# A change to a kernel

A Trainium2 kernel in Tile. Each change is traced through the code before it is run; then its result is given, and at the end why.

## The inputs

From the reference program:

~~~python
D_MODEL = 1024
BATCH = 1
SEQ = 256
DEPTH = 2
GRID_W = 64
CTX_LEN = 256
N_MIXERS = 2
RET_HEADS = 4
RET_QK_DIM = D_MODEL // RET_HEADS
RET_V_DIM = 2 * D_MODEL // RET_HEADS
RET_CHUNK = 128
NAT_HEAD_DIM = 32
NAT_HEADS = D_MODEL // NAT_HEAD_DIM
NAT_WIN_ROWS = 8
NAT_WIN_COLS = 16
MLP_HIDDEN = 4 * D_MODEL
ROPE_BASE = 10000.0
LN_EPS = 1e-5
DN_ALPHA = (2.0 * DEPTH) ** 0.25
DN_BETA = (8.0 * DEPTH) ** -0.25
N_RET_LAYERS = (DEPTH + 1) // 2
N_NAT_LAYERS = DEPTH // 2
PLE_DIM = 256
D_FF = 2752
M_HEADS = 4
M_HEAD_DIM = 256
M_WIDTH = M_HEADS * M_HEAD_DIM
M_CHUNK = 64
CONV_K = 4
A_Q_HEADS = 16
A_KV_HEADS = 4
A_HEAD_DIM = 64
A_GROUP = A_Q_HEADS // A_KV_HEADS
A_WIDTH = A_Q_HEADS * A_HEAD_DIM
A_KV_WIDTH = A_KV_HEADS * A_HEAD_DIM
WINDOW = 128
A_BLOCK = 128
EPS = 1e-6
N_IN = 4 * M_WIDTH + 2 * M_HEADS + A_WIDTH + 2 * A_KV_WIDTH + 2 * D_MODEL
_drawn_inputs = setup_inputs
def setup_inputs(seed=0):
    out = dict(first_inputs(seed))
    for name, value in second_inputs(seed + 1).items():
        if name != "x":
            out[name + "_2"] = value
    return out
def setup_inputs(seed=0):
    import zlib
    import numpy as np
    out = dict(_drawn_inputs(seed))
    spreads = {}
    factors = {'ada_b': 3.061,
     'nat_rpb': 8.0,
     'ffn1_norm_2': 3.969,
     'mix_norm_2': 3.4,
     'm_conv_b_2': 52.312,
     'm_igate_b_2': 200.0,
     'm_out_norm_2': 5.407,
     'a_q_norm_2': 8.0,
     'a_k_norm_2': 8.0,
     'a_sinks_2': 39.318,
     'ffn2_norm_2': 4.056,
     'ple_norm_2': 36.355}
    for name, (base, spread) in spreads.items():
        noise = np.random.default_rng([zlib.crc32(name.encode()), seed]).standard_normal(out[name].shape)
        drawn = base * np.exp(spread * noise) if base else spread * noise
        out[name] = jnp.asarray(drawn.astype(out[name].dtype))
    for name, factor in factors.items():
        out[name] = (out[name] * factor).astype(out[name].dtype)
    return out
~~~

## The kernel

This version passes the check below. Parts that the changes do not touch are left out, as marked.

~~~python
from contextlib import ExitStack
import numpy as np
import concourse.bass as bass
import concourse.tile as tile
from concourse import mybir
F32 = mybir.dt.float32
F32R = mybir.dt.float32r
I32 = mybir.dt.int32
ACTF = mybir.ActivationFunctionType
ALU = mybir.AluOpType
AX = mybir.AxisListType
PSUM = bass.MemoryType.PSUM
P = 128
D = 1024
NK = 8
FF = 2752
# ... lines 17 to 23 stand in the diff
        self.ap, self.at = ap, 0
    def take(self, n):
        src = self.ap[self.at:self.at + P * n].rearrange("(p e) -> p e", p=P)
        self.at += P * n
        return src
class Kern:
    def __init__(self, ctx, tc, a):
        self.tc, self.nc, self.a = tc, tc.nc, a
        self.fixed = False
        pool = lambda n, **k: ctx.enter_context(tc.tile_pool(name=n, bufs=1, **k))
        self.cp = pool("cp")
        self.wp = pool("wp")
        self.ps = pool("ps", space=PSUM)
        self.dp = pool("dp", space=bass.MemoryType.DRAM)
        self.tin = pool("tin")
        self.phase = ctx.enter_context(ExitStack())
    def const(self, name, shape, src=None, tag=None):
        t = self.cp.tile(shape, F32, tag=tag or "c_" + name, name="c_" + name)
        self.nc.sync.dma_start(out=t, in_=self.a[name] if src is None else src)
        return t
    def S(self, tag, shape, dt=F32, name=None):
        name = name or tag
        return self.sb.tile(shape, dt, tag=tag, name=name, bufs=self.bufs[tag])
    def X(self, name, shape=None):
        return self.cp.tile(shape or [P, D], F32, tag="xc", name=name, bufs=3)
    def space(self, name, bufs):
        self.bufs = bufs
        self.phase.close()
        self.sb = self.phase.enter_context(self.tc.tile_pool(name=name, bufs=1, reuse_waits="tile"))
    def tiny(self, name, w=1, dt=F32, rows=P, bufs=None):
        if bufs:
            return self.tin.tile([rows, w], dt, tag="t_" + name, name="t_" + name, bufs=bufs)
        return self.tin.tile([rows, w], dt, tag="tiny", name="t_" + name, bufs=24)
    def acc(self, shape=None, tag="A"):
        return self.ps.tile(shape or [P, 512], F32, tag="ps" + tag, name="ps" + tag, bufs={"A": 4, "B": 2}[tag])
    def tp(self, shape=None):
        return self.ps.tile(shape or [P, 4, P], F32, tag="tp", name="tp", bufs=2)
    def rows(self, src, n=D, tag="s4"):
# ... lines 62 to 84 stand in the diff
        raw = self.wp.tile([P, 2048], F32, tag="raw", name="raw", bufs=2)
        nc.sync.dma_start(out=raw[:, :e], in_=st.take(e))
        parts = []
        nh = 2 if kts > 1 else 1
        h = e // nh
        for i in range(nh):
            hi = self.wp.tile([P, 1024], F32R, tag="hi", name="hi", bufs=5)
            lo = self.wp.tile([P, 1024], F32R, tag="lo", name="lo", bufs=5)
            self.split(hi[:, :h], lo[:, :h], raw[:, i * h:i * h + h])
            parts.append((hi, lo))
        kh = kts // nh
        def get(k):
            hi, lo = parts[k // kh]
# ... lines 98 to 103 stand in the diff
        self.mm(out, sh, mh, start, False)
        self.mm(out, sh, ml, False, False)
        self.mm(out, sl, mh, False, stop)
    def transpose(self, out, in_):
        self.pin(self.nc.tensor.transpose(out, in_, self.ident))
    def pin(self, ins):
        if self.fixed:
            self.tc.keep_in_program_order(ins)
    def rsqrt(self, v, nm, w=1, e=None):
        e = e or (self.nc.gpsimd if w == 1 else self.nc.vector)
        j = self.tiny(nm + "j", w, I32)
        e.tensor_scalar(out=j, in0=v.bitcast(I32), scalar1=-0.5, scalar2=float(0x5F3759DF), op0=ALU.mult, op1=ALU.add)
        y = j.bitcast(F32)
        h = self.tiny(nm + "h", w)
        e.tensor_scalar(out=h, in0=v, scalar1=-0.5, scalar2=None, op0=ALU.mult)
        for r in range(3):
            q = self.tiny(nm + "q", w)
            y2 = self.tiny(nm + "y", w)
# ... lines 122 to 130 left out
    def to_T(self, src, xh, xl, tt, ks):
        o = slice(tt * P, tt * P + P)
        for g in range(0, len(ks), 4):
# ... lines 134 to 136 left out
            for j in range(n):
                self.nc.tensor.transpose(ps[:, j, :], src[:, (g + j) * P:(g + j) * P + P], self.ident)
            self.split(xh[:, k[0]:k[0] + n, o], xl[:, k[0]:k[0] + n, o], ps[:, :n, :])
    def rms_T(self, h, gb, xh, xl, tt):
        nc = self.nc
        ss = self.tiny("ss", 2)
        for n in range(2):
            sq = self.S("s2", [P, 512], name="sq")
            nc.scalar.activation(out=sq, in_=h[:, n * 512:n * 512 + 512], func=ACTF.Square, accum_out=ss[:, n:n + 1])
        v = self.tiny("v")
        nc.gpsimd.tensor_scalar(out=v, in0=ss[:, 0:1], scalar1=1.0 / D, scalar2=1e-6, op0=ALU.mult, op1=ALU.add)
        nc.gpsimd.tensor_scalar(out=v, in0=ss[:, 1:2], scalar1=1.0 / D, scalar2=v, op0=ALU.mult, op1=ALU.add)
        r = self.rsqrt(v, "r")
        for n in range(2):
            o = slice(n * 512, n * 512 + 512)
# ... lines 152 to 163 stand in the diff
                ah, al = act(kk)
                wh, wl = pc(k)
# ... lines 166 to 180 stand in the diff
        c = slice(m * P, m * P + w)
        for k in range(NK):
            wh, wl = pc(k)
            self.mm3(ps, wh[:, c], wl[:, c], xh[:, k, ts], xl[:, k, ts], k == 0, k == NK - 1)
    def wm(self, ps, pc, n, xh, xl, tt, kts=NK, k0=0, kt=NK):
        o = slice(tt * P, tt * P + P)
        for k in range(kts):
            wh, wl = pc(k)
            self.mm3(ps, xh[:, k0 + k, o], xl[:, k0 + k, o], wh[:, :n], wl[:, :n], k0 + k == 0, k0 + k == kt - 1)
    def new_x(self, name="x"):
        tag = "s8" if "s8" in self.bufs else "u8"
        return tuple(self.S(tag, [P, NK, 256], F32R, name=name + x) for x in "hl")
    def ada_setup(self):
# ... lines 194 to 198 left out
        nc.scalar.activation(out=th, in_=c, func=ACTF.Tanh, scale=0.5)
        self.stt(th, th, 1.0, c, ALU.add, ALU.mult)
        self.ts(self.cst[:, :, 0:2], th, 0.5, ALU.mult)
    def ada_w(self, L, kind, c, tag="s8"):
        n = 4 if tag == "s8" else 2
        w = []
        for k in range(0, NK, n):
            t = self.S(tag, [P, n, 512], name="adaw")
            i = (kind * 2 + c) * 2 + k // 4
            src = self.a["ada_w"][L, i * P * 2048:(i + 1) * P * 2048].rearrange("(p k n) -> p k n", p=P, k=4)
            self.nc.sync.dma_start(out=t, in_=src[:, k % 4:k % 4 + n, :])
            w += [t[:, i, :] for i in range(n)]
        return w
    def ada(self, L, kind, c, out=None, w=None, tag="s4"):
        w = w or self.ada_w(L, kind, c, tag)
        ps = self.acc()
# ... lines 215 to 218 left out
        self.copy(s, ps)
        if kind not in (2, 5):
            p2 = self.acc([P, 4, 2], "B")
# ... lines 222 to 225 left out
        else:
            o = slice(c * 512, c * 512 + 512)
            b = self.rows(self.a["ada_b"][L, kind * D + c * 512:kind * D + c * 512 + 512], 512, "s2")
            for r in range(2 - L):
                p2 = self.acc(tag="B")
                self.mm(p2, self.selr[:, r, :], s)
                self.tt(out[:, r, o], p2, b, ALU.add)
    def ada_rows(self, L, kind, out, tag="s4"):
# ... lines 234 to 236 left out
    def fill(self, n=1):
        for _ in range(n):
            if self.work:
                self.work.pop(0)()
    def ln_pair(self, L, i, tag="s8"):
        t = self.S(tag, [P, 2, D], name="lnr")
# ... lines 243 to 245 left out
    def ln(self, t):
        nc = self.nc
        st = self.tiny("bst", 12)
        for n in range(2):
            nc.vector.bn_stats(out=st[:, n * 6:n * 6 + 6], in_=t[:, n * 512:n * 512 + 512])
        mv = self.tiny("bmv", 2)
        nc.vector.bn_aggr(out=mv, in_=st.rearrange("p (n s) -> p n s", s=6))
        v = self.tiny("lv")
# ... lines 254 to 274 left out
    def fold(self, lnc, L, i, kind, r):
        g, b = lnc[:, L, i, 0, :], lnc[:, L, i, 1, :]
        mL = self.mod[L if kind else L + 1]
        sh, sc = mL[:, 3 * (kind > 0) + 0, :, r], mL[:, 3 * (kind > 0) + 1, :, r]
        G = self.tiny(f"G{r}", 8, bufs=1)
        B = self.tiny(f"B{r}", 8, bufs=1)
# ... lines 281 to 287 left out
    def wm4(self, ps, pcs, n, hh, hl, o):
        for k in range(NK):
            wh, wl = pcs[k // 4](k % 4)
            self.mm3(ps, hh[k // 4][:, k % 4, o], hl[k // 4][:, k % 4, o], wh[:, :n], wl[:, :n], k == 0, k == NK - 1)
    def ws4(self, ps, pc, m, hh, hl, o):
        c = slice(m * P, m * P + P)
        for k in range(NK):
            wh, wl = pc(k)
            self.mm3(ps, wh[:, c], wl[:, c], hh[k // 4][:, k % 4, o], hl[k // 4][:, k % 4, o], k == 0, k == NK - 1)
    def decays(self):
# ... lines 298 to 304 left out
        def pair(p):
            out = self.S("s8", [P, 2, 2, 512], name="dec")
            for i in range(2):
                f, b = lg[:, 2 * p + i:2 * p + i + 1], lg[:, 4 + 2 * p + i:5 + 2 * p + i]
                d = out[:, i]
                near, far = d[:, :, 0:256], d[:, :, 256:512]
# ... lines 311 to 322 left out
    def retention(self, x_in):
        nc, a = self.nc, self.a
        hh, hl = self.new_T(512, "rT")
        st, so = Stream(a["ret_in"]), Stream(a["ret_o"])
# ... lines 327 to 348 left out
        acc = [self.X("acc") for _ in range(2)] + self.res
        def project():
            qk = []
            for i in range(2):
                pc = pre.pop(0) if pre else self.piece(st, NK, 256)
                ab = [self.acc() for _ in range(2)]
                for m in range(2):
                    self.ws4(ab[m], pc, m, hh, hl, slice(0, 512))
                t = self.S("s8", [P, 2, 2, 512], F32R, name="rqk")
                for m in range(2):
                    self.split(t[:, 0, m, 0:256], t[:, 1, m, 0:256], ab[m][:, 0:256])
                A, B = ab[0][:, 256:512], ab[1][:, 256:512]
                v = self.S("s2", [P, 2, 256], name="rot")
                w = self.S("s1", [P, 256], name="rotw")
                self.tt(v[:, 0], A, cs[:, 0], ALU.mult)
                self.tt(w, B, cs[:, 1], ALU.mult)
                self.tt(v[:, 0], v[:, 0], w, ALU.subtract)
                w = self.S("s1", [P, 256], name="rotw")
                self.tt(v[:, 1], B, cs[:, 0], ALU.mult)
                self.tt(w, A, cs[:, 1], ALU.mult)
                self.tt(v[:, 1], v[:, 1], w, ALU.add)
                self.split(t[:, 0, :, 256:512], t[:, 1, :, 256:512], v)
                qk.append(t)
            return qk
        def project_v():
            pcs = [self.piece(st, 4, 512) for _ in range(2)]
# ... lines 375 to 381 left out
        def scores(q, k, d):
            pt = []
            for kt in range(4):
                lo = 0 if kt < 2 else 256
                n = 512 - lo
                ps = self.acc(tag="B")
                for m in range(2):
                    ko = slice(kt * P, kt * P + P)
                    self.mm3(ps[:, :n], k[:, 0, m, ko], k[:, 1, m, ko], q[:, 0, m, lo:], q[:, 1, m, lo:], m == 0, m == 1)
                val = self.S("s2", [P, 512], name="rpv")
                self.stt(val[:, :n], ps[:, :n], 1.0 / 16, d[:, kt % 2, 0:n], ALU.mult, ALU.mult)
                t = self.S("s4" if kt < 2 else "s2", [P, 2, n], F32R, name="rp")
                self.split(t[:, 0], t[:, 1], val[:, :n])
                pt.append((t, lo))
            return pt
        def project_g():
            pcs = [self.piece(st, 4, 512) for _ in range(2)]
# ... lines 399 to 407 left out
        def values(pt, vh, vl, sg):
            for pair in range(2):
                os_ = []
                mv = self.tiny("rmv", 4)
                for i in range(2):
                    tt = 2 * pair + i
                    ps = self.acc(tag="BA"[pair])
                    kts = range(2) if pair == 0 else range(4)
                    for n, kt in enumerate(kts):
                        t, lo = pt[kt]
                        o = slice(tt * P - lo, tt * P - lo + P)
                        self.mm3(ps, t[:, 0, o], t[:, 1, o], vh[:, kt], vl[:, kt], n == 0, n == len(kts) - 1)
                    bs = self.tiny("rbs", 6)
                    nc.vector.bn_stats(out=bs, in_=ps)
                    nc.vector.bn_aggr(out=mv[:, 2 * i:2 * i + 2], in_=bs)
                    os_.append(ps)
                m2 = mv.rearrange("p (i s) -> p i s", s=2)
                v = self.tiny("rv", 2)
                self.ts(v, m2[:, :, 1], 1e-5, ALU.add)
                r = self.rsqrt(v, "rn", 2)
                self.ts(r, r, 0.5, ALU.mult)
                self.stt(v, m2[:, :, 0], -1.0, r, ALU.mult, ALU.mult)
                for i in range(2):
                    y = self.S("s2", [P, 512], name="ry")
                    nc.scalar.activation(out=y, in_=os_[i], func=ACTF.Identity, scale=r[:, i:i + 1], bias=v[:, i:i + 1])
                    self.tt(sg[2 * pair + i], y, sg[2 * pair + i], ALU.mult)
        qk = project()
        decay = self.decays()
        dec = [decay(0)]
        self.work = self.ada_cols(0, (3, 4))
        for h in range(4):
# ... lines 439 to 444 left out
            pt = scores(*qk, dec[h // 2][:, h % 2])
            sg = project_g()
            if h == 0:
                dec.append(decay(1))
            if h < 3:
                self.fill()
            values(pt, vh, vl, sg)
            if h < 3:
                qk = project()
            else:
                g2 = self.S("s8", [P, 2, D], name="grow")
                self.work += self.ada_rows(0, 5, g2)
# ... lines 457 to 461 left out
            pcs = [self.piece(so, 4, 512) for _ in range(2)]
            order = [(tt, n) for n in range(2) for tt in range(4)] if h < 3 else [(tt, n) for tt in range(4) for n in range(2)]
            for tt, n in order:
# ... lines 465 to 467 left out
                for k in range(4):
                    wh, wl = pcs[n](k)
                    self.mm3(ps, yh[:, k, o], yl[:, k, o], wh, wl, k == 0, k == 3)
                if h == 0:
                    self.copy(acc[tt][:, c], ps)
# ... lines 473 to 490 left out
    def scaled_bias(self, pair):
        self.copy(pair[:, 1], pair[:, 1], ALPHA)
    def mlp0(self, acc, hh, hl, g2):
        nc, a = self.nc, self.a
        s1, s2 = Stream(a["mlp1_0"]), Stream(a["mlp2_0"])
        for qt in range(4):
            fh, fl = self.new_T(512, "f")
            for j in range(4):
                pc = self.piece(s1, NK, 256)
                for m in range(2):
                    ps = self.acc()
                    self.ws4(ps, pc, m, hh, hl, slice(0, 512))
                    k = 2 * j + m
                    r = self.S("s2", [P, 512], name="relu")
                    nc.scalar.activation(out=r, in_=ps, func=ACTF.Relu)
                    self.tt(r, r, r, ALU.mult)
                    self.split(fh[k // 4][:, k % 4, :], fl[k // 4][:, k % 4, :], r)
                if j in (0, 2, 3):
                    self.fill()
            for n in range(2):
                c = slice(n * 512, n * 512 + 512)
                pcs = [self.piece(s2, 4, 512) for _ in range(2)]
                for tt in range(4):
                    ps = self.acc()
                    self.wm4(ps, pcs, 512, fh, fl, slice(tt * P, tt * P + P))
                    t = self.S("s2", [P, 512], name="yt")
                    self.tt(t, ps, g2[:, int(tt < 2), c], ALU.mult)
# ... lines 518 to 547 stand in the diff
            k3 = lambda t: t.rearrange("p (r c) -> p r c", c=64)
            w3 = lambda t, b: t[:, 416 * b:416 * b + 160].rearrange("p (r c) -> p r c", c=40)
            for i, o in enumerate((slice(256, 512), slice(0, 256), slice(256, 512))):
# ... lines 551 to 563 stand in the diff
                else:
                    for b in range(2):
                        self.split(w3(x0, b), w3(x1, b), k3(ps)[:, :, 24 * b:24 * b + 40])
                    bounces[m] = self.dp.tile([2, P, 832], F32, tag="bounce", name="bounce", bufs=3)
                    nc.sync.dma_start(out=bounces[m].rearrange("x p n -> p x n"), in_=x.bitcast(F32))
                yield
        def stack(m):
            src = bounces.pop(m).rearrange("x (h d) n -> x d h n", d=32)
            stacks[m] = self.S("st", [96, 4, 832], F32R, name="nst")
            sf = stacks[m].bitcast(F32)
            nc.sync.dma_start(out=sf[0:32, :, 0:576], in_=src[0, :, :, 0:576])
# ... lines 575 to 622 stand in the diff
            for j in range(2):
                for hd in range(2):
                    g = 32 * (2 * h2 + hd)
                    c = slice(P * m + g, P * m + g + 32)
                    self.mm(po[g:g + 32, :], vc[:, j, c], pts[hd][:, 1, 2 * j:2 * j + 2, :].rearrange("p b q -> p (b q)"), j == 0, False)
            for b in range(2):
                for j in range(2):
                    for hd in range(2):
                        g = 32 * (2 * h2 + hd)
# ... lines 632 to 677 stand in the diff
        hid = [self.new_x("f1") for _ in range(4)]
        for j in range(16):
            pc = self.piece(s1, NK, 256)
            fh, fl = hid[j // 4]
            k0 = 2 * j % 8
            if j == 0:
                for tt in range(2):
                    ps = self.acc([P, 256])
                    o = slice(tt * P, tt * P + P)
                    for k in range(NK):
                        wh, wl = pc(k)
                        self.mm3(ps, xh[k // 4][:, k % 4, o], xl[k // 4][:, k % 4, o], wh, wl, k == 0, k == NK - 1)
                    r = self.S("s1", [P, 256], name="relu1")
                    nc.scalar.activation(out=r, in_=ps, func=ACTF.Relu)
# ... lines 692 to 695 left out
            for m in range(2):
                self.ws4(ps[:, m, :], pc, m, xh, xl, slice(0, 256))
            r = self.S("s2", [P, 2, 256], name="relu")
            nc.scalar.activation(out=r, in_=ps, func=ACTF.Relu)
            self.tt(r, r, r, ALU.mult)
            self.split(fh[:, k0:k0 + 2, :], fl[:, k0:k0 + 2, :], r)
        def done(tt, n, ps):
# ... lines 703 to 706 left out
        self.gemm_tok(Stream(a["mlp2_1"]), 32, lambda k: (hid[k // 8][0][:, k % 8], hid[k // 8][1][:, k % 8]), lambda k: P, done)
    def first(self):
# ... lines 709 to 712 left out
        self.res = [self.cp.tile([P, D], F32, name=f"res{i}") for i in range(2)]
        x_in = [a["ctx"][0:P], a["ctx"][P:256], a["x"][0:P], a["x"][P:256]]
        acc, g2 = self.retention(x_in)
        lnc = self.lnc
        hh, hl = self.new_T(512, "mT")
# ... lines 718 to 720 left out
        for tt in range(4):
            self.ln(acc[tt])
            self.mod_T(acc[tt], *GB[int(tt < 2)], hh, hl, slice(tt * P, tt * P + P))
        for tt in range(4):
            self.res_rows(acc[tt], pair)
        g1 = self.X("g1")
        self.work += self.ada_cols(1, (0, 1, 3, 4)) + self.ada_rows(1, 2, g1.rearrange("p (r n) -> p r n", r=1))
        self.mlp0(acc, hh, hl, g2)
        self.fill(len(self.work))
        self.space("l1", NAT)
        hh, hl = self.new_T(512, "nT")
        pair = self.ln_pair(0, 1, "u8")
        self.scaled_bias(pair)
        GB = [self.fold(lnc, 0, 1, 0, r) for r in range(2)]
        for tt in range(4):
            self.ln(acc[tt])
            self.mod_T(acc[tt], *GB[int(tt < 2)], hh, hl, slice(tt * P, tt * P + P))
        acc = acc[2:]
        for t in acc:
            self.res_rows(t, pair)
        self.nat(acc, hh, hl, g1)
        self.space("l2", MIX)
        x = self.new_x("pT")
        hh, hl = ([t[:, 0:4, :], t[:, 4:8, :]] for t in x)
        pair = self.ln_pair(1, 0)
        self.scaled_bias(pair)
        G, B = self.fold(lnc, 1, 0, 1, 0)
        for tt in range(2):
# ... lines 749 to 751 left out
        self.work = self.ada_rows(1, 5, g2, "s8")
# ... lines 753 to 765 left out
    def ffn(self, h, norm, wgu, wd):
# ... lines 767 to 769 left out
        for tt in range(2):
            self.rms_T(h[tt], gb, xh, xl, tt)
        hid = [self.new_x(f"hid{i}") for i in range(3)]
        st, sd = Stream(wgu), Stream(wd)
        def act(k):
            th, tl = hid[k // 8]
            return th[:, k % 8, :], tl[:, k % 8, :]
        for j in range(11):
            n = min(256, FF - j * 256)
            hh, hl = hid[j // 4]
# ... lines 780 to 814 left out
        def done(tt, n, ps):
# ... lines 816 to 818 left out
    def mix(self, h, L):
# ... lines 820 to 823 left out
        for tt in range(2):
            self.rms_T(h[tt], gb, xh, xl, tt)
        st = Stream(a["w_in"][L])
# ... lines 827 to 839 left out
        for j in range(6):
            pc = self.piece(st, NK, 256)
# ... lines 842 to 870 left out
        nc.vector.reciprocal(out=z, in_=z)
# ... lines 872 to 887 left out
        for tt in range(2):
# ... lines 889 to 896 left out
        for tt in range(2):
# ... lines 898 to 910 left out
        for j in range(8):
            pc = self.piece(st, NK, 256)
# ... lines 913 to 928 left out
        units = {}
        def scores(p, n):
            nb = n + 1
            mx = self.tiny("mx", 8)
            sc = {}
# ... lines 934 to 945 left out
            nm = self.tiny("nm", 8)
# ... lines 947 to 961 left out
        def values(p, n):
            nb = n + 1
            sc = units.pop((p, n))
            pts = {}
            for kb in range(nb):
                for s in range(2):
                    ps = self.tp()
                    for g in range(4):
                        nc.tensor.transpose(ps[:, g, :], sc[g, s][:, sl(kb, P)], self.ident)
                    pt = self.S("s2", [P, 512], name="apt")
                    self.copy(pt, ps.rearrange("p g q -> p (g q)"))
                    pts[kb, s] = pt
            ops = self.acc()
            for kb in range(nb):
                for s in range(2):
                    self.mm(ops[64 * s:64 * s + 64, :], av[:, kb, sl(2 * p + s, 64)], pts[kb, s], kb == 0, kb == nb - 1)
            o3 = ops.rearrange("p (g q) -> p g q", g=4)
            self.split(ha[:, sl(p, 4), sl(n, P)], hal[:, sl(p, 4), sl(n, P)], o3)
# ... lines 980 to 984 left out
        def gate(dst, j):
            pc = self.piece(st, NK, 256)
# ... lines 987 to 990 left out
        def value(j):
            pc = self.piece(st, NK, 256)
# ... lines 993 to 1061 left out
        def done(tt, n, ps):
# ... lines 1063 to 1078 left out
    def ple(self, h, L, pj):
# ... lines 1080 to 1082 left out
        for tt in range(2):
            self.rms_T(h[tt], gb, xh, xl, tt)
        def done(tt, n, ps):
# ... lines 1086 to 1103 left out
    def run(self, out):
        h = self.first()
        self.second(h)
        for tt in range(2):
            self.nc.sync.dma_start(out=out[tt * P:tt * P + P], in_=h[tt])
def _pc(w, k0, kts, cols):
    return w[k0 * P:(k0 + kts) * P, cols].reshape(kts, P, -1).transpose(1, 0, 2).reshape(-1)
# ... lines 1111 to 1127 left out
def layout_second(x):
    f = {}
    L = 2
# ... lines 1131 to 1133 left out
    for b in ("ffn1", "ffn2"):
        f[b + "_gu"] = np.stack([_gu(x[b + "_w_gate_2"][i], x[b + "_w_up_2"][i]) for i in range(L)])
        f[b + "_d"] = np.stack([_down(x[b + "_w_down_2"][i]) for i in range(L)])
# ... lines 1137 to 1141 left out
    for i in range(L):
        w = x["w_in_2"][i]
        parts = _colsets(w, np.concatenate([o[5] + hc, r(6), r(7)]))
        parts += [_pc(w, 0, NK, np.concatenate([r(3), r(4)]))]
        parts += _colsets(w, r(0)) + _both(w, r(1), r(2)) + _both(w, r(8), r(9))
        win.append(_cat(parts))
    f["w_in"] = np.stack(win)
    f["conv"] = np.stack([np.concatenate([x["m_conv_w_2"][i], x["m_conv_b_2"][i][None]]).reshape(5, 16, P).transpose(2, 1, 0) for i in range(L)])
    f["gate_b"] = np.stack([np.stack([x["m_igate_b_2"][i], x["m_fgate_b_2"][i]], 1) for i in range(L)])
    f["a_gain"] = np.stack([np.stack([np.tile(x["a_q_norm_2"][i], 2), np.tile(x["a_k_norm_2"][i], 2)], 1) for i in range(L)])
    f["sinks"] = x["a_sinks_2"][:, heads]
    f["w_a"] = np.stack([_down(x["w_branch_a_2"][i][hc]) for i in range(L)])
    f["w_m"] = np.stack([_down(x["w_branch_m_2"][i]) for i in range(L)])
    f["w_out"] = np.stack([_down(x["w_out_2"][i]) for i in range(L)])
    f["ple_gate"] = np.stack([_down(x["ple_gate_w_2"][i]) for i in range(L)])
    f["ple_proj"] = np.stack([_down(x["ple_proj_w_2"][i]) for i in range(L)])
    f["pT"] = np.stack([x["p_2"][i, 0].T.reshape(2, P, 256).transpose(1, 0, 2) for i in range(L)])
    q, k = np.arange(P)[:, None], np.arange(256)[None]
    rel = P + q - k
    f["swa_mask"] = np.where((rel >= 0) & (rel < P), 0.0, NEG).astype(np.float32)
    f["tri"] = np.where(np.arange(P)[:, None] <= np.arange(P)[None], 0.0, NEG).astype(np.float32)
    f["sel4"] = np.repeat(np.eye(4, dtype=np.float32)[:, :, None], P, 2)
    f["ident"] = np.eye(P, dtype=np.float32)
    return f
def layout_first(x):
# ... lines 1167 to 1170 left out
    f["cT"] = np.stack([x["c"][0], x["c_ctx"]], 1).reshape(NK, P, 2).transpose(1, 0, 2)
    f["ada_w"] = np.stack([_cat([_pc(w, k, 4, slice(c, c + 512)) for c in range(0, 6 * D, 512) for k in (0, 4)]) for w in x["ada_w"]])
# ... lines 1173 to 1175 left out
    f["lnc"] = np.stack([x["ln_g"], x["ln_b"]], 2).reshape(2, 2, 2, NK, P).transpose(4, 0, 1, 2, 3)
    w = x["ret_w_in"][0]
    rot = np.concatenate([np.r_[0:64] + 128 * i + 64 * j for j in range(2) for i in range(2)])
    parts = []
    for h in range(4):
        parts += [_pc(w, 0, NK, o + 256 * h + rot) for o in (0, D)]
        for o in (2 * D, 4 * D):
            parts += [_pc(w, k, 4, slice(o + 512 * h, o + 512 * h + 512)) for k in (0, 4)]
    f["ret_in"] = _cat(parts)
    w = x["ret_w_o"][0]
    f["ret_o"] = _cat([_pc(w, 4 * h, 4, slice(n, n + 512)) for h in range(4) for n in (0, 512)])
    f["decay"] = x["ret_decay"][0].reshape(-1)
    t = np.arange(256)
    inv = (1.0 / (np.float32(10000.0) ** (np.arange(0, 128, 2, dtype=np.float32) / np.float32(128)))).astype(np.float32)
    ang = np.concatenate([(t // 64).astype(np.float32)[:, None] * inv, (t % 64).astype(np.float32)[:, None] * inv], 1).T
    f["rope"] = np.stack([np.cos(ang), np.sin(ang)], 1).astype(np.float32)
    j, i = np.arange(256)[:, None], np.arange(256)[None]
    both = [np.concatenate([np.maximum(i - j, 0), 256 + i - j], 1), np.concatenate([np.maximum(j - i, 0), 256 + j - i], 1)]
    f["dist"] = np.stack([t.reshape(2, P, 512) for t in both]).transpose(2, 0, 1, 3).astype(np.float32)
    s = np.zeros((P, 2), np.float32)
    for g in range(4):
        for r in range(2):
            s[32 * g + r, r] = 1
    f["selc"] = s
    f["selr"] = np.repeat(s[:, :, None], P, 2)
    w1, w2 = x["mlp_w1"], x["mlp_w2"]
    for i in range(2):
        f[f"mlp1_{i}"] = _cat([_pc(w1[i], 0, NK, slice(c, c + 256)) for c in range(0, 4 * D, 256)])
# ... lines 1204 to 1211 stand in the diff
    b, r, c, i, cc = np.ix_(range(2), range(4), range(32), range(4), range(40))
    q, k = 32 * b + c, 24 * b + cc
    start = np.clip(q - 8, 0, 48)
    inside = (k >= start) & (k < start + 16)
    loc = rpb[:, i - r + 7, np.clip(k - q + 15, 0, 30)]
    loc = np.where(np.broadcast_to(inside, (2, 4, 32, 4, 40))[None], loc, np.float32(NEG)).reshape(32, 2, P, 160)
    f["nat_bias"] = loc.reshape(16, 4, P, 160).transpose(0, 2, 1, 3)
    return f
_OUT = ((1, 256, 1024), "float32")
def kernel(**inputs):
    import concourse.bacc as _bacc
    from concourse.bass_utils import run_bass_kernel_spmd as _run
# ... lines 1224 to 1230 left out
    out = nc.dram_tensor("out_0_dram", (256, D), F32, kind="ExternalOutput").ap()
    with tile.TileContext(nc) as tc:
        with ExitStack() as ctx:
            Kern(ctx, tc, a).run(out)
    r = _run(nc, [arrays], core_ids=[0])
    return r.results[0]["out_0_dram"].reshape(1, 256, D)
~~~

## The check

Each version is built for the chip and then run in the instruction-level simulator with its race detector on. The run must end, and the outputs must be finite and agree with the reference within bounds. A version can fail by a data race, a semaphore race, a deadlock, NaN or inf, wrong values, a read of memory that it has not written, or a refusal by the build. The simulator fills memory that was never written with NaN and refuses most reads of bytes that still belong to an earlier tile. Tile gives a tile its slot at its first write; tiles of one tag take their slots in the order in which the code first writes them, while other ready work may be reordered; a deadlock over slots is found when the kernel is built. The race detector takes semaphore waits and drains, with what follows from them, as order. Queue order serves between TensorE's matmuls and transposes, except in the row-tile case below; on another engine it does not order a compute instruction's write after an earlier compute instruction's read, whatever the distance. It also counts as data races, when nothing orders them, two engines on one PSUM bank and 32-partition quadrant, reads included; two matmuls from different row tiles of one tiling mode into one bank and quadrant; and two Pool instructions in which different Q7 cores both read or both write the same 16 partitions, the cores being counted from each operand's start partition. A wait on an engine's compute instruction covers its earlier compute instructions. Most reads of SBUF or PSUM bytes last written under another tensor's name are refused, padding included.

## Change 1, to the kernel above

~~~diff
--- before.py
+++ after.py
@@ -17,7 +17,7 @@
 NEG = -1.0e30
 ALPHA = float(np.float32(4.0 ** 0.25))
 RET = {"s8": 12, "s4": 5, "s2": 9, "s1": 2}
-NAT = {"hT": 4, "vc": 1, "vw": 2, "st": 2, "u8": 2, "u6": 4, "nb": 3, "s2": 3}
+NAT = {"hT": 4, "vc": 1, "vw": 2, "st": 2, "u8": 2, "nx": 2, "sc": 4, "nb": 3, "s2": 3}
 MIX = {"s8": 13, "s4": 1, "s2": 9, "s1": 2}
 class Stream:
     def __init__(self, ap):
@@ -62,23 +62,27 @@
         t = self.S(tag, [P, n], name="row")
         self.nc.sync.dma_start(out=t, in_=src.partition_broadcast(P))
         return t
+    def act(self, out, in_, func, **k):
+        self.pin(self.nc.scalar.activation(out=out, in_=in_, func=func, **k))
     def copy(self, out, in_, scale=None):
         if scale is None:
-            self.nc.scalar.activation(out=out, in_=in_, func=ACTF.Copy)
+            self.act(out, in_, ACTF.Copy)
         else:
-            self.nc.scalar.activation(out=out, in_=in_, func=ACTF.Copy, scale=scale)
+            self.act(out, in_, ACTF.Copy, scale=scale)
     def tt(self, out, a, b, op):
-        return self.nc.vector.tensor_tensor(out=out, in0=a, in1=b, op=op)
+        self.pin(self.nc.vector.tensor_tensor(out=out, in0=a, in1=b, op=op))
     def ts(self, out, a, s1, op0, s2=None, op1=None):
         if s2 is None:
-            self.nc.vector.tensor_scalar(out=out, in0=a, scalar1=s1, scalar2=None, op0=op0)
+            self.pin(self.nc.vector.tensor_scalar(out=out, in0=a, scalar1=s1, scalar2=None, op0=op0))
         else:
-            self.nc.vector.tensor_scalar(out=out, in0=a, scalar1=s1, scalar2=s2, op0=op0, op1=op1)
+            self.pin(self.nc.vector.tensor_scalar(out=out, in0=a, scalar1=s1, scalar2=s2, op0=op0, op1=op1))
     def stt(self, out, a, s, b, op0, op1):
-        self.nc.vector.scalar_tensor_tensor(out=out, in0=a, scalar=s, in1=b, op0=op0, op1=op1)
+        self.pin(self.nc.vector.scalar_tensor_tensor(out=out, in0=a, scalar=s, in1=b, op0=op0, op1=op1))
+    def least(self, out, a, b, start, low):
+        self.pin(self.nc.vector.tensor_tensor_reduce(out=out, in0=a, in1=b, scale=-1.0, scalar=start, op0=ALU.add, op1=ALU.min, accum_out=low))
     def split(self, hi, lo, src):
         self.copy(hi, src)
-        return self.tt(lo, src, hi.bitcast(F32), ALU.subtract)
+        self.tt(lo, src, hi.bitcast(F32), ALU.subtract)
     def piece(self, st, kts, n):
         nc = self.nc
         e = kts * n
@@ -98,6 +102,24 @@
             o = (k % kh) * n
             return hi[:, o:o + n], lo[:, o:o + n]
         return get
+    def late_piece(self, st):
+        raw = self.wp.tile([P, 2048], F32, tag="raw", name="raw", bufs=2)
+        self.nc.sync.dma_start(out=raw, in_=st.take(2048))
+        parts = []
+        def step():
+            if step.at % 2 == 0:
+                parts.append([self.wp.tile([P, 1024], F32R, tag=t, name=t, bufs=5) for t in ("hi", "lo")])
+            hi, lo = parts[-1]
+            o = slice(512 * (step.at % 2), 512 * (step.at % 2) + 512)
+            self.split(hi[:, o], lo[:, o], raw[:, 512 * step.at:512 * step.at + 512])
+            step.at += 1
+            return step.at < 4
+        step.at = 0
+        def get(k, n):
+            hi, lo = parts[k * n // 1024]
+            o = k * n % 1024
+            return hi[:, o:o + n], lo[:, o:o + n]
+        return get, step
     def mm(self, out, lhsT, rhs, start=True, stop=True):
         self.pin(self.nc.tensor.matmul(out, lhsT, rhs, start=start, stop=stop))
     def mm3(self, out, sh, sl, mh, ml, start, stop):
@@ -152,12 +174,17 @@
             xn = self.S("s2", [P, 512], name="xn")
             self.stt(xn, h[:, o], r, gb[:, o], ALU.mult, ALU.mult)
             self.to_T(xn, xh, xl, tt, list(range(4 * n, 4 * n + 4)))
-    def gemm_tok(self, st, kt, act, kr, done, width=D):
+    def gemm_tok(self, *args, **k):
+        for _ in self.gemm_steps(*args, **k):
+            pass
+    def gemm_steps(self, st, kt, act, kr, done, width=D, early=()):
         nn = width // 512
-        pd = [[self.acc(tag=g) for _ in range(nn)] for g in "BA"]
+        pd = [[], []]
         npc = kt // 2
         def run(i, tt, pc):
             o = slice(tt * P, tt * P + P)
+            if i == 0:
+                pd[tt] = [self.acc(tag="BA"[tt]) for _ in range(nn)]
             for k in range(2):
                 kk = 2 * i + k
                 r = kr(kk)
@@ -166,15 +193,19 @@
                 for n in range(nn):
                     m = slice(n * 512, n * 512 + 512)
                     self.mm3(pd[tt][n], ah[:r, o], al[:r, o], wh[:r, m], wl[:r, m], kk == 0, kk == kt - 1)
+                    yield
         tail = min(2, npc)
-        for i in range(npc - tail):
+        for tt in range(2):
+            for i, pc in enumerate(early):
+                yield from run(i, tt, pc)
+        for i in range(len(early), npc - tail):
             pc = self.piece(st, 2, width)
             for tt in range(2):
-                run(i, tt, pc)
+                yield from run(i, tt, pc)
         last = [(i, self.piece(st, 2, width)) for i in range(npc - tail, npc)]
         for tt in range(2):
             for i, pc in last:
-                run(i, tt, pc)
+                yield from run(i, tt, pc)
             for n in range(nn):
                 done(tt, n, pd[tt][n])
     def ws(self, ps, pc, m, w, xh, xl, ts):
@@ -518,30 +549,35 @@
                     self.tt(acc[tt][:, c], acc[tt][:, c], t, ALU.add)
     def nat(self, acc, hh, hl, g1):
         nc, a = self.nc, self.a
-        st = Stream(a["nat_in"])
+        st, so = Stream(a["nat_in"]), Stream(a["nat_o"])
         vc = self.S("vc", [P, 2, D], name="nvc")
         vn = self.S("u8", [P, 2, D], name="nvl")
         vw = [self.S("vw", [80, 2, D], name="nvw") for _ in range(2)]
-        for n in range(2):
-            pcs = [self.piece(st, 4, 512) for _ in range(2)]
-            c = slice(n * 512, n * 512 + 512)
-            for tt in range(4):
-                ps = self.acc()
-                self.wm4(ps, pcs, 512, hh, hl, slice(tt * P, tt * P + P))
-                self.copy((vc if tt < 2 else vn)[:, tt % 2, c], ps)
-        for b in range(2):
-            for i in range(2):
-                nc.sync.dma_start(out=vw[b][40 * i:40 * i + 40, :, :], in_=vn[64 * i + 24 * b:64 * i + 24 * b + 40, :, :])
         self.zero = self.cp.tile([P, 256], F32, tag="k2", name="zero")
         nc.vector.memset(self.zero, 0.0)
+        sc32 = float(np.float32(32 ** -0.5))
+        pieces, bounces, stacks, pos, units, pts, stats, nbs = [], {}, {}, {}, {}, {}, {}, {}
+        def values_in(n):
+            pc = pieces.pop(0)[0]
+            c = slice(n * 256, n * 256 + 256)
+            for tt in range(4):
+                ps = self.acc([P, 256], "B")
+                o = slice(tt * P, tt * P + P)
+                for k in range(NK):
+                    wh, wl = pc(k, 256)
+                    self.mm3(ps, hh[k // 4][:, k % 4, o], hl[k // 4][:, k % 4, o], wh, wl, k == 0, k == NK - 1)
+                    if k == NK - 1:
+                        self.copy((vc if tt < 2 else vn)[:, tt % 2, c], ps)
+                        if tt == 3:
+                            for b in range(2):
+                                for i in range(2):
+                                    nc.sync.dma_start(out=vw[b][40 * i:40 * i + 40, :, c], in_=vn[64 * i + 24 * b:64 * i + 24 * b + 40, :, c])
+                    if k % 2 == 1:
+                        yield
         oh, ol = self.new_x("no")
-        sc32 = float(np.float32(32 ** -0.5))
-        pieces, bounces, stacks, pos, units, pts = {}, {}, {}, {}, {}, {}
-        def load(m):
-            pieces[m] = self.piece(st, NK, 256)
         def project(m):
-            pc = pieces.pop(m)
-            x = self.S("u6", [P, 2, 832], F32R, name="nx")
+            pc = pieces.pop(0)[0]
+            x = self.S("nx", [P, 2, 832], F32R, name="nx")
             x0, x1 = x[:, 0], x[:, 1]
             q4 = lambda t: t.rearrange("p (r b c) -> p b r c", b=2, c=32)
             qo = lambda t: t[:, 576:832].rearrange("p (b r c) -> p b r c", b=2, c=32)
@@ -551,13 +587,13 @@
                 ps = self.acc([P, 256], "B")
                 for k in range(NK):
                     c = slice(P * (i > 0), P * (i > 0) + P)
-                    wh, wl = pc(k)
+                    wh, wl = pc(k, 256)
                     self.mm3(ps, wh[:, c], wl[:, c], hh[k // 4][:, k % 4, o], hl[k // 4][:, k % 4, o], k == 0, k == NK - 1)
-                    if k == 3:
+                    if k in (1, 3, 5):
                         yield
                 if i == 0:
                     for b in range(2):
-                        nc.scalar.activation(out=qo(x1)[:, b], in_=q4(ps)[:, b], func=ACTF.Copy, scale=sc32)
+                        self.act(qo(x1)[:, b], q4(ps)[:, b], ACTF.Copy, scale=sc32)
                         self.stt(qo(x0)[:, b], q4(ps)[:, b], sc32, qo(x1)[:, b].bitcast(F32), ALU.mult, ALU.subtract)
                 elif i == 1:
                     self.split(x0[:, 160:416], x1[:, 160:416], ps)
@@ -575,48 +611,53 @@
             nc.sync.dma_start(out=sf[0:32, :, 576:832], in_=src[1, :, :, 576:832])
             nc.sync.dma_start(out=sf[32:64], in_=src[0])
             nc.sync.dma_start(out=sf[64:96], in_=src[1])
-        def scores(m, h2):
-            mx, rs = self.tiny("nmx", 8), self.tiny("nrs", 4)
-            nb = self.S("nb", [P, 4, 160], name="nb")
-            nc.sync.dma_start(out=nb, in_=a["nat_bias"][2 * m + h2])
-            s4 = self.S("u6", [P, 4, 416], name="nsc")
-            sc = units[m, h2] = [s4[:, i, :] for i in range(4)]
-            for i in range(4):
-                hd, b = 2 * h2 + i // 2, i % 2
-                s = stacks[m][:, hd, :]
+        def bias(u):
+            nbs[u] = self.S("nb", [P, 4, 160], name="nb")
+            nc.sync.dma_start(out=nbs[u], in_=a["nat_bias"][u // 2])
+        def scores(u):
+            m, h = divmod(u, 4)
+            if h % 2 == 0:
+                bias(u)
+            s = stacks[m][:, h, :]
+            sc = units[u] = self.S("sc", [P, 2, 416], name="nsc")
+            lo, nm, rs = self.tiny("nlo", 2), self.tiny("nnm", 2), self.tiny("nrs", 2)
+            stats[u] = nm, rs
+            for b in range(2):
                 ps = self.acc([P, 416])
                 self.mm(ps, s[:, 576 + P * b:576 + P * b + P], s[:, 160 * b:160 * b + 416])
                 loc, far = (slice(0, 160), slice(160, 416)) if b == 0 else (slice(256, 416), slice(0, 256))
-                for j, (o, t) in enumerate(((loc, nb[:, i, :]), (far, self.zero))):
-                    nc.vector.tensor_tensor_reduce(out=sc[i][:, o], in0=ps[:, o], in1=t, scale=1.0, scalar=NEG, op0=ALU.add, op1=ALU.max, accum_out=mx[:, 4 * j + i:4 * j + i + 1])
-                if i == 1:
-                    yield
-            nm = self.tiny("nnm", 4)
-            self.tt(nm, mx[:, 0:4], mx[:, 4:8], ALU.max)
-            self.ts(nm, nm, -1.0, ALU.mult)
-            for i in range(4):
-                nc.scalar.activation(out=sc[i], in_=sc[i], func=ACTF.Exp, bias=nm[:, i:i + 1], accum_out=rs[:, i:i + 1])
-            r = self.tiny("nr", 4)
-            nc.vector.reciprocal(out=r, in_=rs)
-            for i in range(4):
-                self.ts(sc[i], sc[i], r[:, i:i + 1], ALU.mult)
-            yield
-        def turn(m, h2, hd):
-            sc = units[m, h2]
+                nb = nbs[u - h % 2][:, 2 * (h % 2) + b, :]
+                self.least(sc[:, b, loc], ps[:, loc], nb, -NEG, lo[:, b:b + 1])
+                self.least(sc[:, b, far], ps[:, far], self.zero, lo[:, b:b + 1], nm[:, b:b + 1])
+        def exps(u):
+            nm, rs = stats[u]
+            sc = units[u]
+            for b in range(2):
+                self.act(sc[:, b], sc[:, b], ACTF.Exp, scale=-1.0, bias=nm[:, b:b + 1], accum_out=rs[:, b:b + 1])
+        def norm(u):
+            rs = stats.pop(u)[1]
+            sc = units[u]
+            r = self.tiny("nr", 2)
+            self.pin(nc.vector.reciprocal(out=r, in_=rs))
+            for b in range(2):
+                self.ts(sc[:, b], sc[:, b], r[:, b:b + 1], ALU.mult)
+        def turn(u):
+            sc = units.pop(u)
             pl = self.tp([80, 4, P])
             pc_ = self.tp([P, 4, P])
+            t = pts[u % 2] = self.X("npt", [P, 2, 4, P])
             for b in range(2):
-                s = sc[2 * hd + b]
-                lo, co = (0, 160) if b == 0 else (256, 0)
+                lo = 256 * b
                 for j in range(2):
-                    self.transpose(pl[:, 2 * b + j, :], s[:, lo + 80 * j:lo + 80 * j + 80])
-                    self.transpose(pc_[:, 2 * j + b, :], s[:, co + P * j:co + P * j + P])
-            t = self.X("npt", [P, 2, 4, P])
+                    self.transpose(pl[:, 2 * b + j, :], sc[:, b, lo + 80 * j:lo + 80 * j + 80])
             self.copy(t[:80, 0], pl)
+            for b in range(2):
+                co = 160 * (1 - b)
+                for j in range(2):
+                    self.transpose(pc_[:, 2 * j + b, :], sc[:, b, co + P * j:co + P * j + P])
             self.copy(t[:, 1], pc_)
-            pts[hd] = t
-        def values(m, h2):
-            del units[m, h2]
+        def values(u):
+            m, h2 = u // 4, u % 4 // 2
             if h2 == 0:
                 pos[m] = self.acc([P, 256])
             po = pos[m]
@@ -632,46 +673,82 @@
                         c = slice(P * m + g, P * m + g + 32)
                         self.mm(po[g:g + 32, P * b:P * b + P], vw[b][:, j, c], pts[hd][:80, 0, 2 * b + j, :], False, b + j == 2)
             if h2 == 1:
-                p4 = po.rearrange("p (b r c) -> p b r c", b=2, c=32)
+                p4 = pos.pop(m).rearrange("p (b r c) -> p b r c", b=2, c=32)
                 o4 = lambda t: t[:, m, :].rearrange("p (r b c) -> p b r c", b=2, c=32)
                 for b in range(2):
                     self.split(o4(oh)[:, b], o4(ol)[:, b], p4[:, b])
-        def step(*gens):
-            for g in gens:
-                next(g, None)
-        self.fixed = True
-        for m in range(3):
-            load(m)
-        for m in range(3):
-            for _ in project(m):
-                pass
-            load(m + 3)
-            if m < 2:
-                stack(m)
-        for h2 in range(2):
-            for _ in scores(0, h2):
-                pass
-        for m in range(8):
-            p = project(m + 3) if m < 5 else iter(())
-            for h2 in range(2):
-                sc = scores(m + 1, h2) if m < 7 else iter(())
-                turn(m, h2, 0)
-                step(p)
-                turn(m, h2, 1)
-                step(sc, p, sc, p)
-                values(m, h2)
-                if h2 == 0 and m < 6:
-                    stack(m + 2)
-            step(p, p)
-            if m + 6 < 8:
-                load(m + 6)
-        self.fixed = False
+        v, qk = [(4, values_in(n)) for n in range(4)], [(3, project(m)) for m in range(8)]
+        order = [v[0], *qk[0:4], v[1], *qk[4:6], v[2], *qk[6:8], v[3]]
+        left = [12, 2]
+        cuts = []
+        def load():
+            n = left[0] > 0
+            if left[1 - n]:
+                left[1 - n] -= 1
+                pieces.append(self.late_piece(st if n else so))
+                cuts.append(pieces[-1][1])
+        def cut():
+            if cuts and not cuts[0]():
+                cuts.pop(0)
+                load()
         def done(tt, n, ps):
             c = slice(n * 512, n * 512 + 512)
             t = self.S("s2", [P, 512], name="yt")
             self.tt(t, ps, g1[:, c], ALU.mult)
             self.tt(acc[tt][:, c], acc[tt][:, c], t, ALU.add)
-        self.gemm_tok(Stream(a["nat_o"]), NK, lambda k: (oh[:, k], ol[:, k]), lambda k: P, done)
+        out = self.gemm_steps(so, NK, lambda k: (oh[:, k], ol[:, k]), lambda k: P, done, early=[lambda k, i=i: pieces[i][0](k, D) for i in range(2)])
+        def work():
+            for every, g in order:
+                for n, _ in enumerate(g):
+                    if n % every == 0:
+                        cut()
+                    yield
+            while cuts:
+                cut()
+                yield
+            for _ in range(8):
+                yield next(out)
+        def go(n):
+            for _ in range(n):
+                next(w, None)
+        w = work()
+        self.fixed = True
+        load()
+        load()
+        for _ in range(4):
+            cut()
+        go(16 + 12)
+        stack(0)
+        go(12)
+        stack(1)
+        scores(0)
+        go(4)
+        exps(0)
+        scores(1)
+        go(4)
+        norm(0)
+        exps(1)
+        scores(2)
+        go(4)
+        nxt = 2
+        for u in range(32):
+            turn(u)
+            if u < 31:
+                norm(u + 1)
+            go(2)
+            if u + 3 < 32:
+                scores(u + 3)
+            if u + 2 < 32:
+                exps(u + 2)
+            go(3)
+            if u % 2 == 1:
+                values(u)
+            if nxt in bounces and u >= 4 * nxt - 8:
+                stack(nxt)
+                nxt += 1
+        self.fixed = False
+        for _ in out:
+            pass
     def mlp1(self, acc, xh, xl, g2):
         nc, a = self.nc, self.a
         s1 = Stream(a["mlp1_1"])
@@ -1204,8 +1281,9 @@
     f["mlp2_0"] = _cat([_pc(w2[0], 8 * q + k, 4, slice(n, n + 512)) for q in range(4) for n in (0, 512) for k in (0, 4)])
     f["mlp2_1"] = _down(w2[1])
     w = x["nat_w_in"][0]
-    parts = [_pc(w, k, 4, slice(2 * D + n, 2 * D + n + 512)) for n in (0, 512) for k in (0, 4)]
-    parts += [_pc(w, 0, NK, np.r_[P * m:P * m + P, D + P * m:D + P * m + P]) for m in range(8)]
+    qk = [_pc(w, 0, NK, np.r_[P * m:P * m + P, D + P * m:D + P * m + P]) for m in range(8)]
+    v = [_pc(w, 0, NK, slice(2 * D + n, 2 * D + n + 256)) for n in range(0, D, 256)]
+    parts = [v[0], *qk[0:4], v[1], *qk[4:6], v[2], *qk[6:8], v[3]]
     f["nat_in"] = _cat(parts)
     f["nat_o"] = _down(x["nat_w_o"][0])
     rpb = x["nat_rpb"][0]
~~~

### Trace

1. The diff, hunk by hunk.
 - `NAT`: `u6: 4` becomes `nx: 2` and `sc: 4`; `u8: 2` stays.
 - Helpers: `act`, `tt`, `ts` and `stt` now go through `pin`; `least` is new (tensor_tensor_reduce with scale -1 and min).
 - `late_piece`: tags raw (2), hi (5) and lo (5), cut in four steps of 512 columns.
 - `gemm_steps`: a generator with `early` pieces; PSUM tags B and A, taken when i is 0.
 - `nat`: `values_in(n)` becomes a generator over 256 columns, writing `vc`, `vn` and `vw`; `project` yields more often.
 - `bias`, `scores`, `exps`, `norm`, `turn` and `values` go by unit u = 0..31; `work` and `go` interleave them.
 - Layout: the `nat_in` parts are reordered.

2. Space: the old u6 took 4 x 2·832·4 = 26624 bytes. The new tags take 2 x 6656 + 4 x 3328 = 26624 bytes. No growth.

3. Does the weight order agree? `order` is v0, qk0–3, v1, qk4–5, v2, qk6–7, v3, and `parts` lists the same. Each part is 8·256 = 2048 elements per partition, and `get(k, 256)` returns part k//4 at offset (k%4)·256. For `nat_o`, `get(k, 1024)` returns part k at offset 0. They agree.

4. Are pieces cut before use? Four cuts precede the first generator. Each generator makes four more: 16 yields at every 4, or 12 yields at every 3. So piece i+1 is complete when generator i ends. There are 14 pieces and 56 cuts: 4 + 48, with 4 left for the `while cuts` loop. Live hi tiles are two being read and two being cut, and a fifth slot is free. A raw tile is reloaded only after its fourth cut. This closes by count.

5. Step numbers in `work`: v0 ends at 16, qk0 28, qk1 40, qk2 52, qk3 64, v1 80, qk4 92, qk5 104, v2 120, qk6 132, qk7 144, v3 160, the last cuts 164, the eight `out` steps 172. Before the loop 28 + 12 + 4 + 4 + 4 = 52 steps are taken; each u takes 5. So the work done by the end of u is 52 + 5(u+1).

6. Is `oh` read early by `next(out)`? The `out` steps are 165–172, in u = 22 and 23. They read kk 0..3 of tt 0, written by values(3), (7), (11) and (15). These come earlier. Tag B has no other user by then, since project and `values_in` end at 160. Closes.

7. Stacks: st has 2 slots. stack(nxt) is emitted at u = 4·nxt-8, after scores up to 4·nxt-5, the last unit of m = nxt-2. For nxt = 2 that is u = 0, after scores(3). For nxt = 6, u = 16 ends at 137, and qk6 ended at 132. For nxt = 7, u = 20 ends at 157, against 144. Each stack precedes the first scores that needs it, at u = 4·nxt-3. Closes.

8. Are V columns ready? values(9), the first for m = 2, comes at 102, after v1 at 80. values(17) comes at 142, after v2 at 120. values(25) comes after v3 at 160. Closes.

9. Softmax: `sc` holds -(s + bias). The second `least` starts from `lo`, so `nm` is the negated maximum, and `exps` gives exp(s - max), provided scale applies to the sum. One operand is in PSUM and one in SBUF, which the Trainium skill's PSUM page allows for VectorE. sc lives over u..u+3, four slots. Tiny tiles in flight stay well below 24.

10. Tag u8: who takes its slots? `new_x` chooses `tag = "s8" if "s8" in self.bufs else "u8"`, and `NAT` has no s8. So the users in this phase are `pair = self.ln_pair(0, 1, "u8")`, `vn = self.S("u8", ...)`, and `oh, ol = self.new_x("no")`: four tiles of 8192 bytes on two slots. In first-write order, pair takes one slot, vn (written in v0) takes the other, `oh` follows pair, and `ol` must follow whichever is released next.

11. Is `vn` finished when `ol` is first written? Formerly all of V was projected and its `vw` DMAs issued before any unit, so vn was dead. Now vn is written by `self.copy((vc if tt < 2 else vn)[:, tt % 2, c], ps)` in all four `values_in`, and read by `in_=vn[64 * i + 24 * b:...]` in each, the last at step 160. `ol` is first written in `self.split(o4(oh)[:, b], o4(ol)[:, b], p4[:, b])` of values(3), since that is the first u with h2 = 1. That comes at work step 52 + 20 = 72. Parts 1, 2 and 3 of vn still lie ahead.

12. Can vn's remaining accesses run ahead of that write? The VectorE half of `split` is `self.tt(lo, ...)`, now pinned while `self.fixed` is True. So every later pinned VectorE instruction stays behind it. Piece 5, for v1, was cut in steps 53–64, so v1's matmuls may go on. v2 needs piece 8, whose lo halves are cut in qk5, steps 93–104: pinned VectorE writes behind the blocked one. v3 likewise. So vn's last write waits for VectorE, and VectorE waits for vn's slot.

13. Could `oh` or pair supply a slot? `oh` lives until the output GEMM, after the loop. Pair gives up just one slot, and `oh` takes it first, its copy coming before the subtraction. Nothing else has tag u8. The cycle does not depend on the schedule: ol's slot → release of vn → v2 and v3 → cuts on VectorE → the write of ol.

14. Remaining place: npt. Tag xc has three slots; g1 holds one and the other two serve pts[0] and pts[1], read by values(u) before turn(u+1). Closes.

15. Weighing: weight order, stacks, banks and softmax close on the printed lines. The u8 slots do not: vn, `oh` and `ol` are live together on two slots, and pinned VectorE order closes the cycle. It is certain on every schedule and is met while slots are assigned. The forecast is that the build finds a deadlock.

Verdict before the run: it deadlocks (chance of passing: 4 in 100).

### Result

The version deadlocked.

~~~text
DeadlockException: Deadlock detected!
Tile c_swa_mask_11040 (needed by I-11041, InstDMACopy from kernel.py::42) is waiting for a slot of tag 'k1' of pool 'cp' (bufs=1); all of that tag's slots are held by c_selr_258.
Tile t_gbias_20374 (needed by I-20375, InstDMACopy from kernel.py::907) is waiting for a slot of tag 't_gbias' (without tag= or offset=, a tile's tag is its name) of pool 'tin' (bufs=1); all of that tag's slots are held by t_gbias_13007.
Tile t_again_20376 (needed by I-20377, InstDMACopy from kernel.py::909) is waiting for a slot of tag 't_again' (without tag= or offset=, a tile's tag is its name) of pool 'tin' (bufs=1); all of that tag's slots are held by t_again_13009.
Tile t_sink_20378 (needed by I-20379, InstDMACopy from kernel.py::911) is waiting for a slot of tag 't_sink' (without tag= or offset=, a tile's tag is its name) of pool 'tin' (bufs=1); all of that tag's slots are held by t_sink_13011.
Tile c_sel4_11044 (needed by I-11045, InstDMACopy from kernel.py::42) is waiting for a slot of tag 'k2' of pool 'cp' (bufs=1); all of that tag's slots are held by zero_6397.
Tile nol_6400 (needed by I-7224, InstTensorTensor from kernel.py::73) is waiting for a slot of tag 'u8' of pool 'l1' (bufs=2); all of that tag's slots are held by noh_6399, nvl_6394.
Tile raw_7297 (needed by I-7298, InstDMACopy from kernel.py::107) is waiting for a slot of tag 'raw' (without tag= or offset=, a tile's tag is its name) of pool 'wp' (bufs=2); all of that tag's slots are held by raw_6885, raw_7056.
Tile nb_7667 (needed by I-7668, InstDMACopy from kernel.py::616) is waiting for a slot of tag 'nb' (without tag= or offset=, a tile's tag is its name) of pool 'l1' (bufs=3); all of that tag's slots are held by nb_7176, nb_7333, nb_7495.
If the tiles on a line above must be live at the same time, raise bufs= for their tag or give some of them another tag.
  line 1310, in kernel: with tile.TileContext(nc) as tc:
~~~

## Trying a fix

Steps 10 to 13 found this fault: nol_6400, needed by I-7224, waits for tag u8, whose two slots noh_6399 and nvl_6394 hold. The repair must end nvl's hold early; a third 8192-byte slot would cost space, while each V part needs only 2048 bytes.

~~~diff
--- before.py
+++ after.py
@@ -552,5 +552,4 @@
         st, so = Stream(a["nat_in"]), Stream(a["nat_o"])
         vc = self.S("vc", [P, 2, D], name="nvc")
-        vn = self.S("u8", [P, 2, D], name="nvl")
         vw = [self.S("vw", [80, 2, D], name="nvw") for _ in range(2)]
         self.zero = self.cp.tile([P, 256], F32, tag="k2", name="zero")
@@ -559,4 +558,5 @@
         pieces, bounces, stacks, pos, units, pts, stats, nbs = [], {}, {}, {}, {}, {}, {}, {}
         def values_in(n):
+            vn = self.S("s2", [P, 2, 256], name="nvl")
             pc = pieces.pop(0)[0]
             c = slice(n * 256, n * 256 + 256)
@@ -568,9 +568,9 @@
                     self.mm3(ps, hh[k // 4][:, k % 4, o], hl[k // 4][:, k % 4, o], wh, wl, k == 0, k == NK - 1)
                     if k == NK - 1:
-                        self.copy((vc if tt < 2 else vn)[:, tt % 2, c], ps)
+                        self.copy(vc[:, tt % 2, c] if tt < 2 else vn[:, tt % 2, :], ps)
                         if tt == 3:
                             for b in range(2):
                                 for i in range(2):
-                                    nc.sync.dma_start(out=vw[b][40 * i:40 * i + 40, :, c], in_=vn[64 * i + 24 * b:64 * i + 24 * b + 40, :, c])
+                                    nc.sync.dma_start(out=vw[b][40 * i:40 * i + 40, :, c], in_=vn[64 * i + 24 * b:64 * i + 24 * b + 40, :, :])
                     if k % 2 == 1:
                         yield
~~~

Each V part now has its own 2048-byte tile in s2, dead once its four vw DMAs end. Four parts share three slots, so the fourth waits only for the first part's earlier DMAs. The s2 tile yt comes after the loop. Tag u8 then serves pair, oh and ol, with pair finished before nat, and space does not grow. The risk left is a value or race fault in the new softmax or interleaving, which the deadlock hid. Chance of passing: 85 in 100.

The patched version passed the check.

The run confirms that the deadlock is gone and that softmax, interleaving and outputs pass the check; the patched version was not run on a chip. The patch cures the fault for the check: `nvl` no longer shares u8 with `oh` and `ol`. The late pieces and the interleaved loop stay. What it adds is slight: the fourth V part reuses an s2 slot, normally waiting for the first part's DMAs.

## Why change 1 failed

A tile keeps its slot until its last access. A deadlock follows when that access can only come after the write that waits for the slot, and no other slot of the tag can come free. Here the last accesses of `vn` need pieces cut by pinned VectorE subtractions, which are queued behind the blocked one.

Before the change every V projection and every `vw` DMA was issued ahead of the units, so `vn` was dead when `ol` needed its slot.

On a chip. The build stops while the instructions are being ordered, so no program exists and nothing reaches a chip.

The trace in hindsight. Steps 10 to 13 decided it: they counted the u8 tiles against the slots and followed the pinned VectorE order that closes the ring. The message also settles that `pair` had released its slot. One clause of step 12 goes too far: "so v1's matmuls may go on" can hold at most up to step 77. The matmuls of steps 78 to 80 come after `turn(5)` in pinned TensorE order, and its transposes need `norm(5)`, which is queued on VectorE behind the blocked subtraction. So the last copy of v1 into `vn` and its `vw` DMAs are caught in the ring as well.

The counts hold in a recount: 26624 bytes before and after, 14 pieces and 56 cuts, work steps 160, 164 and 172, and piece 8 cut in steps 93 to 104. Step 3's `nat_o` layout rests on the left-out body of `_down`. The patched version keeps the weight order, stacks and softmax that the trace closed, and it passed.

To carry over. When a change spreads a producer's writes and reads over a pinned, interleaved loop, recount the live tiles of each tag its buffer shares. Check whether releasing that buffer needs work queued behind the write that waits for its slot.
